# A change to a kernel

A Trainium2 kernel in Tile for eight cores. Each change is traced through the code before it is run; then its result is given, and at the end why.

## The inputs

From the reference program:

~~~python
D_MODEL = 1024
BATCH = 1
SEQ = 512
DEPTH = 2
GRID_W = 64
CTX_LEN = 256
N_MIXERS = 2
N_MLA_LAYERS = (DEPTH + N_MIXERS - 1) // N_MIXERS
N_POOL_LAYERS = DEPTH // N_MIXERS
MLA_HEADS = 8
QK_NOPE_DIM = 128
QK_ROPE_DIM = 64
V_HEAD_DIM = 128
Q_LORA_RANK = 384
KV_LORA_RANK = 256
MLA_IN_DIM = Q_LORA_RANK + KV_LORA_RANK + QK_ROPE_DIM
ROPE_THETA = 10000.0
Q_BLOCK = 128
POOL_WINDOWS = (2, 4, 8, 16)
N_POOL_GROUPS = 4
POOL_GROUP_DIM = D_MODEL // N_POOL_GROUPS
PEER_HEADS = 8
PEER_N_KEYS = 128
PEER_N_EXPERTS = PEER_N_KEYS * PEER_N_KEYS
PEER_QUERY_DIM = 256
PEER_HALF = PEER_QUERY_DIM // 2
PEER_TOPK = 16
PEER_BLOCK = 128
LN_EPS = 1e-5
RMS_EPS = 1e-6
DEEPNORM_ALPHA = (2.0 * DEPTH) ** 0.25
DEEPNORM_BETA = (8.0 * DEPTH) ** -0.25
N_MOD = 6
kernel_name = "hybrid_mla_pool_peer_prefix_dit"
~~~

The reference program's inputs, by name, type and shape, before any split over the cores:

~~~text
x: bfloat16 [1, 512, 1024]
c: bfloat16 [1, 1024]
ctx: bfloat16 [1, 256, 1024]
c_ctx: bfloat16 [1024]
w_mod: bfloat16 [2, 1024, 6144]
b_mod: bfloat16 [2, 6144]
ln_g: bfloat16 [2, 2, 1024]
ln_b: bfloat16 [2, 2, 1024]
mla_w_in: bfloat16 [1, 1024, 704]
mla_q_norm: bfloat16 [1, 384]
mla_kv_norm: bfloat16 [1, 256]
mla_w_uq: bfloat16 [1, 384, 1536]
mla_w_ukv: bfloat16 [1, 256, 2048]
mla_w_o: bfloat16 [1, 1024, 1024]
pool_w_in: bfloat16 [1, 1024, 1024]
pool_w_grp: bfloat16 [1, 4, 256, 256]
pool_scale: bfloat16 [1, 1024]
pool_w_out: bfloat16 [1, 1024, 1024]
peer_w_q: bfloat16 [2, 1024, 2048]
peer_k1: bfloat16 [2, 8, 128, 128]
peer_k2: bfloat16 [2, 8, 128, 128]
peer_u: bfloat16 [2, 16384, 1024]
peer_v: bfloat16 [2, 16384, 1024]
~~~

## The kernel

This version passes the check below.

~~~python
import numpy as np
from concourse import bass, mybir
from concourse.masks import make_identity
AF = mybir.ActivationFunctionType
OP = mybir.AluOpType
AX = mybir.AxisListType
BF = mybir.dt.bfloat16
F32 = mybir.dt.float32
I32 = mybir.dt.int32
GRP = [list(range(8))]
KB = 1024
ALPHA = (2.0 * 2) ** 0.25
CORES = ("core_a", "core_b", "hbm")
def input_shard_spec():
    return {
        "x": (None, CORES, None),
        "ctx": (None, CORES, None),
        "mla_w_uq": (None, None, CORES),
        "mla_w_ukv": (None, None, CORES),
        "peer_u": (None, CORES, None),
        "peer_v": (None, CORES, None),
    }
def _rope_tables():
    rows_n = 512 // 64
    row = np.repeat(np.arange(rows_n), 64).astype(np.float32)
    col = np.tile(np.arange(64), rows_n).astype(np.float32)
    freqs = (10000.0 ** (-np.arange(16, dtype=np.float32) / 16)).astype(np.float32)
    ang = np.concatenate([row[:, None] * freqs, col[:, None] * freqs], axis=-1).astype(np.float32)
    return np.cos(ang).astype(np.float32), np.sin(ang).astype(np.float32)
def _tables():
    cos, sin = _rope_tables()
    kt = np.zeros((8, 128, 96), np.float32)
    kt[:, 0:64, 64:] = 2.0
    for r in range(8):
        c, s = 2 * cos[64 * r:64 * r + 64].T, 2 * sin[64 * r:64 * r + 64].T
        kt[r, :, :64] = np.concatenate([c, c, s, s], axis=0)
    qt = np.concatenate([cos.T, cos.T, sin.T, sin.T], axis=0).astype(np.float32)
    full = np.zeros((4, 512, 512), np.float32)
    for g, w in enumerate((2, 4, 8, 16)):
        for t in range(512):
            lo, hi = max(t - w // 2, 0), min(t + w // 2, 512)
            full[g, lo:hi, t] += 1.0 / (hi - lo)
            full[g, t, t] -= 1.0
    own = np.zeros((8, 128, 256), np.float32)
    hA0 = np.zeros((8, 128, 256), np.float32)
    hA1 = np.zeros((8, 128, 256), np.float32)
    hB = np.zeros((8, 64, 256), np.float32)
    hC = np.zeros((8, 64, 256), np.float32)
    for r in range(8):
        for g in range(4):
            blk = full[g][:, 64 * r:64 * r + 64]
            o = blk[64 * r:64 * r + 64]
            own[r, 0:64, g * 64:g * 64 + 64] = o
            own[r, 64:128, g * 64:g * 64 + 64] = o
            for q in range(8):
                if q == r:
                    continue
                first = blk[64 * q:64 * q + 8]
                last = blk[64 * q + 56:64 * q + 64]
                hA0[r, q * 16:q * 16 + 8, g * 64:g * 64 + 64] = last
                hA1[r, q * 16 + 8:q * 16 + 16, g * 64:g * 64 + 64] = first
                hB[r, q * 8:q * 8 + 8, g * 64:g * 64 + 64] = first
                hC[r, q * 8:q * 8 + 8, g * 64:g * 64 + 64] = last
    x0 = np.concatenate([own[:, 0:64], hB], axis=1)
    x1 = np.concatenate([hC, own[:, 64:128]], axis=1)
    pb = np.concatenate([x0, x1, hA0, hA1], axis=2)
    pair = np.zeros((128, 128), np.float32)
    for p in range(128):
        for q in range(128):
            if p % 64 == q % 64:
                pair[p, q] = 0.5
    iota7 = np.broadcast_to(np.arange(128, dtype=np.int32)[None], (128, 128)).copy()
    return kt, qt, pb, pair, iota7
def kernel(tc, ins, outs):
    nc = tc.nc
    V, S, P, T = nc.vector, nc.scalar, nc.gpsimd, nc.tensor
    kt_np, qt_np, pb_np, pair_np, iota7_np = _tables()
    ktab = nc.inline_tensor(kt_np, name="ktab")
    qtab = nc.inline_tensor(qt_np, name="qtab")
    pbtab = nc.inline_tensor(pb_np, name="pbtab")
    pairtab = nc.inline_tensor(pair_np, name="pairtab")
    iotatab = nc.inline_tensor(iota7_np, name="iotatab")
    eyetab = nc.inline_tensor(np.eye(128, dtype=np.float32), name="eyetab")
    pid = nc.gpsimd.partition_id()
    from contextlib import ExitStack
    st = ExitStack()
    R = st.enter_context(tc.sbuf_pool(name="R", bufs=1))
    SP_ = st.enter_context(tc.sbuf_pool(name="small", bufs=1))
    PS = st.enter_context(tc.psum_pool(name="ps", bufs=4))
    ET = mybir.EngineType
    st.enter_context(tc.manual_schedule(engines={ET.PE, ET.Activation, ET.DVE, ET.SP, ET.Pool}))
    SYNC = mybir.DependencyInfo(mybir.DependencyClass.Sync, mybir.DependencyReason.DATA)
    def rt(shape, dt, off, name):
        return R.tile(shape, dt, offset=off, name=name)
    def sm(shape, dt, name, **kw):
        return SP_.tile(shape, dt, name=name, **kw)
    def psA(shape=(128, 512), dt=F32, name="psa"):
        return PS.tile(list(shape), dt, tag="a", name=name)
    def psT(shape=(128, 512), dt=F32, name="pst"):
        return PS.tile(list(shape), dt, tag="t", name=name)
    dma = nc.sync.dma_start
    chain = []
    def bulk(out, in_, after=None, depth=3):
        i = dma(out=out, in_=in_)
        if len(chain) >= depth:
            tc.add_manual_dep(i.ins, chain[-depth].ins.name, SYNC)
        if after is not None:
            tc.add_manual_dep(i.ins, after.ins.name, SYNC)
        chain.append(i)
        return i
    def bcast(out, src, **kw):
        with tc.collective(replica_groups=GRP, shared_outs=[out], sems=1) as cc:
            inc = cc.remote_dma_broadcast_einops(out, src, remote_sem=cc.sems[0], **kw)
            cc.wait_inc(cc.sems[0], inc, acquire=[out])
    oA, oB, oC, oD, oF, oG, oH, oI, oJ, oK = [k * KB for k in (0, 32, 64, 96, 112, 128, 144, 160, 168, 172)]
    def newton(y, b, nh, steps, wide):
        for _ in range(steps):
            if wide:
                V.tensor_mul(b, y, y)
                V.tensor_mul(b, b, nh)
            else:
                V.scalar_tensor_tensor(out=b, in0=y, scalar=nh, in1=y, op0=OP.mult, op1=OP.mult)
            V.scalar_tensor_tensor(out=y, in0=b, scalar=1.5, in1=y, op0=OP.add, op1=OP.mult)
    def rsqrt(out, x, sign, eps, w, steps):
        a = SP_.tile([128, w], F32, tag=f"rsa{w}", name="rsa")
        b = SP_.tile([128, w], F32, tag=f"rsb{w}", name="rsb")
        nh = SP_.tile([128, w], F32, tag=f"rsc{w}", name="rsc")
        V.tensor_scalar(out=a[:], in0=x, scalar1=sign, scalar2=eps, op0=OP.mult, op1=OP.add)
        V.tensor_scalar(out=nh[:], in0=x, scalar1=-0.5 * sign, scalar2=-0.5 * eps, op0=OP.mult, op1=OP.add)
        V.tensor_scalar(out=b[:].bitcast(I32), in0=a[:].bitcast(I32), scalar1=1, scalar2=None, op0=OP.logical_shift_right)
        V.tensor_scalar(out=out.bitcast(I32), in0=b[:].bitcast(I32), scalar1=-1.0, scalar2=float(0x5F3759DF), op0=OP.mult, op1=OP.add)
        newton(out, b[:], nh[:], steps, w > 1)
    def warm_pe(n, ps_of=psT):
        ps = ps_of([128, 256], F32, "warmp")
        for _ in range(n):
            T.matmul(ps[:], lhsT=idb[:], rhs=idf[:].bitcast(BF), start=True, stop=True)
    idb = sm([128, 128], BF, "idb")
    idf = sm([128, 128], F32, "idf")
    pairm = sm([128, 128], F32, "pairm")
    iob = sm([128, 128], BF, "iob")
    onesf = sm([128, 128], F32, "onesf")
    V.memset(onesf[:], 1.0)
    onesb = sm([128, 128], BF, "onesb")
    V.memset(onesb[:], 1.0)
    rows = sm([77, 128], BF, "rows")
    rowsb = rt([96, 128], BF, oJ + 2 * KB, "rowsb")
    cc_t = sm([128, 2, 8], BF, "cc_t")
    warm = sm([128, 1], F32, "warm")
    V.memset(warm[:], 0.0)
    nc.scalar.dma_start(out=cc_t[:, 0, :], in_=ins["c"].rearrange("o (p k) -> p (o k)", k=8))
    nc.scalar.dma_start(out=cc_t[:, 1, :], in_=ins["c_ctx"].rearrange("(p k) -> p k", k=8))
    nc.scalar.dma_start(out=idf[:], in_=eyetab[:, :])
    S.activation(warm[:], warm[:], AF.Exp)
    pid_s = nc.sync.partition_id()
    wsrc = ins["w_mod"].rearrange("i (p k) n -> i p k n", k=8)
    wm0a = rt([128, 8, 256], BF, oK, "wm0a")
    for k in range(0, 8, 4):
        dma(out=wm0a[:, k:k + 4, :], in_=wsrc[0][:, k:k + 4, bass.ds(pid_s * 256, 256)])
    x96 = rt([96, 1024], BF, oI, "x96")
    dma(out=x96[0:64, :], in_=ins["x"][0])
    dma(out=x96[64:96, :], in_=ins["ctx"][0])
    dma(out=rowsb[:], in_=ins["b_mod"].rearrange("i (k p) -> (i k) p", p=128))
    w_in = rt([128, 8, 704], BF, oG, "w_in")
    wisrc = ins["mla_w_in"][0].rearrange("(k p) n -> p k n", p=128)
    for k in range(0, 8, 2):
        bulk(w_in[:, k:k + 2, :], wisrc[:, k:k + 2, :], depth=2)
    dma(out=rows[0:32, :], in_=ins["ln_g"].rearrange("i j (k p) -> (i j k) p", p=128))
    dma(out=rows[32:64, :], in_=ins["ln_b"].rearrange("i j (k p) -> (i j k) p", p=128))
    dma(out=rows[64:67, :], in_=ins["mla_q_norm"].rearrange("o (k p) -> (o k) p", p=128))
    dma(out=rows[67:69, :], in_=ins["mla_kv_norm"].rearrange("o (k p) -> (o k) p", p=128))
    dma(out=rows[69:77, :], in_=ins["pool_scale"].rearrange("o (k p) -> (o k) p", p=128))
    xb = rt([128, 512], BF, oJ, "xb")
    dma(out=xb[0:64, :], in_=ins["x"][0][:, 0:512])
    dma(out=xb[64:128, :], in_=ins["x"][0][:, 512:1024])
    dma(out=pairm[:], in_=pairtab[:, :])
    wm0b = rt([128, 8, 512], BF, oF, "wm0b")
    for k in range(0, 8, 2):
        bulk(wm0b[:, k:k + 2, :], wsrc[0][:, k:k + 2, bass.ds(2048 + pid_s * 512, 512)], depth=2)
    ktb = rt([128, 96], F32, oG + 14976, "ktb")
    P.dma_start(out=ktb[:], in_=ktab[bass.ds(pid, 1), :, :].rearrange("o p f -> (o p) f"))
    uqr = rt([128, 3, 192], BF, oG + 11264, "uqr")
    ukv = rt([128, 2, 256], BF, oG + 12416, "ukv")
    qtb = rt([128, 512], F32, oB + 30720, "qtb")
    iota7 = sm([128, 128], I32, "iota7")
    P.iota(iob[:], [[1, 128]], base=0, channel_multiplier=0, allow_small_or_imprecise_dtypes=True)
    ex = sm([128, 2, 8], F32, "ex")
    sil = sm([128, 2, 8], F32, "sil")
    silT = sm([128, 8, 4], BF, "silT")
    S.activation(ex[:], cc_t[:], AF.Exp, scale=-1.0)
    V.tensor_scalar(out=ex[:], in0=ex[:], scalar1=1.0, scalar2=1e38, op0=OP.add, op1=OP.min)
    V.reciprocal(ex[:], ex[:])
    V.tensor_mul(sil[:], ex[:], cc_t[:])
    for q in range(2):
        V.tensor_copy(silT[:, :, 2 * q], sil[:, q, :])
        V.tensor_tensor(out=silT[:, :, 2 * q + 1], in0=sil[:, q, :], in1=silT[:, :, 2 * q], op=OP.subtract)
    V.tensor_copy(idb[:], idf[:])
    def modulation_mm(wm, n, nq, ps_of=psA):
        ps = ps_of([128, n, 2 * nq], F32, "mps")
        for j in range(n):
            for k in range(8):
                T.matmul(ps[:, j, :], lhsT=wm[:, k, j * 128:(j + 1) * 128], rhs=silT[:, k, 0:2 * nq], start=(k == 0), stop=(k == 7))
        return ps
    def modulation(ps, n, nq, bias, name, send=True):
        loc = sm([128, n, 2 * nq], F32, f"modl4{name}")
        modl = sm([128, n, nq], F32, f"modl{name}")
        V.tensor_copy(loc[:], ps[:])
        lv = loc[:].rearrange("p j (q h) -> p j q h", h=2)
        V.tensor_add(modl[:], lv[:, :, :, 0], lv[:, :, :, 1])
        allm = sm([128, 8, n, nq], F32, f"moda{name}")
        ex_ = (allm[:].rearrange("p r j q -> p r (j q)"), modl[:].rearrange("p j q -> p (j q)"))
        if send:
            bcast(*ex_, repeat="R p f -> S p R f")
        av = allm[:].rearrange("p r j q -> p (r j) q")
        def finish():
            V.tensor_tensor(out=av, in0=av, in1=bias.unsqueeze(2).to_broadcast([128, 8 * n, nq]), op=OP.add)
        return (av, finish) if send else (av, finish, ex_)
    psmA = modulation_mm(wm0a, 2, 2)
    xT = psT([128, 8, 64], BF, "xT")
    cT = psT([128, 8, 32], BF, "cT")
    for k in range(8):
        T.transpose(xT[:, k, :], x96[0:64, k * 128:(k + 1) * 128], idb[0:64, 0:64])
        T.transpose(cT[:, k, :], x96[64:96, k * 128:(k + 1) * 128], idb[64:96, 64:96])
    cols = sm([128, 77], F32, "cols")
    bcol = sm([128, 96], F32, "bcol")
    bps = psT([128, 96], BF, "bps")
    T.transpose(bps[:], rowsb[:], idb[0:96, 0:96])
    lng = lambda i, j: cols[:, (i * 2 + j) * 8:(i * 2 + j) * 8 + 8]
    lnb = lambda i, j: cols[:, 32 + (i * 2 + j) * 8:32 + (i * 2 + j) * 8 + 8]
    qg = cols[:, 64:67]
    kvg = cols[:, 67:69]
    psc = cols[:, 69:77]
    modA, finA = modulation(psmA, 2, 2, bcol[:, 0:16], "a")
    V.tensor_copy(bcol[:], bps[:])
    V.tensor_scalar(out=bcol[:, 8:16], in0=bcol[:, 8:16], scalar1=1.0, scalar2=None, op0=OP.add)
    ax = sm([128, 512], F32, "ax")
    hxf = rt([128, 8, 64], F32, oB + 15360, "hxf")
    hcf = rt([128, 8, 32], F32, oB + 17408, "hcf")
    hxh = rt([128, 8, 96], BF, oB + 18432, "hxh")
    hxl = rt([128, 8, 96], BF, oB + 19968, "hxl")
    warm_pe(18, psA)
    finA()
    for kh in range(2):
        ks = slice(kh * 4, kh * 4 + 4)
        for k in range(kh * 4, kh * 4 + 4):
            V.tensor_scalar(out=hxf[:, k, :], in0=xT[:, k, :], scalar1=modA[:, 8 + k, 0:1], scalar2=modA[:, k, 0:1], op0=OP.mult, op1=OP.add)
            S.activation(hcf[:, k, :], cT[:, k, :], AF.Identity, scale=modA[:, 8 + k, 1:2], bias=modA[:, k, 1:2])
        V.tensor_copy(hxh[:, ks, 0:64], hxf[:, ks, :])
        S.copy(hxh[:, ks, 64:96], hcf[:, ks, :])
    for kh in range(2):
        ks = slice(kh * 4, kh * 4 + 4)
        V.tensor_sub(hxl[:, ks, 0:64], hxf[:, ks, :], hxh[:, ks, 0:64])
        P.tensor_sub(hxl[:, ks, 64:96], hcf[:, ks, :], hxh[:, ks, 64:96])
    wkr = rt([128, 8, 128], BF, oF + 12 * KB, "wkr")
    V.tensor_copy(wkr[:, :, 0:64], w_in[:, :, 640:704])
    V.tensor_scalar(out=wkr[:, :, 64:96], in0=w_in[:, :, 672:704], scalar1=-1.0, scalar2=None, op0=OP.mult)
    V.tensor_copy(wkr[:, :, 96:128], w_in[:, :, 640:672])
    zkv = [psA([128, 96], F32, f"zkv{j}") for j in range(2)]
    zkr = psA([128, 96], F32, "zkr")
    zcq = psA([128, 3, 64], F32, "zcq")
    for hl, hx_ in enumerate((hxh, hxl)):
        for k in range(8):
            a = dict(start=(hl == 0 and k == 0), stop=(hl == 1 and k == 7))
            for j in range(2):
                T.matmul(zkv[j][:], lhsT=w_in[:, k, 384 + j * 128:512 + j * 128], rhs=hx_[:, k, :],
                         **a)
            T.matmul(zkr[:], lhsT=wkr[:, k, :], rhs=hx_[:, k, :], **a)
    for j in range(3):
        for hl, hx_ in enumerate((hxh, hxl)):
            for k in range(8):
                T.matmul(zcq[:, j, :], lhsT=w_in[:, k, j * 128:j * 128 + 128], rhs=hx_[:, k, 0:64],
                         start=(hl == 0 and k == 0), stop=(hl == 1 and k == 7))
    cps = psT([128, 77], BF, "cps")
    T.transpose(cps[:], rows[:], idb[0:77, 0:77])
    V.tensor_copy(cols[:], cps[:])
    dma(out=uqr[:], in_=ins["mla_w_uq"][0].rearrange("(k p) n -> p k n", p=128))
    uqx = rt([128, 3, 256], BF, oG + 13440, "uqx")
    sqk = rt([128, 2, 96], F32, oB + 21504, "sqk")
    sqq = rt([128, 3, 64], F32, oB + 22272, "sqq")
    rkq = rt([128, 160], F32, oB + 23040, "rkq")
    krt = rt([128, 96], F32, oB + 23680, "krt")
    kvs = rt([128, 2, 3, 96], BF, oB + 24576, "kvs")
    cqs = rt([128, 2, 3, 64], BF, oB + 25728, "cqs")
    kvf = rt([128, 2, 96], F32, oB + 26496, "kvf")
    cqf = rt([128, 3, 64], F32, oB + 27648, "cqf")
    for j in range(2):
        S.activation(sqk[:, j, :], zkv[j][:], AF.Square, scale=256.0 ** -0.5)
    V.tensor_mul(krt[:], zkr[:], ktb[:])
    S.activation(sqq[:], zcq[:], AF.Square, scale=384.0 ** -0.5)
    ssk = psT([128, 160], F32, "ssk")
    krd = psT([128, 96], F32, "krd")
    for j in range(2):
        T.matmul(ssk[:, 0:96], lhsT=onesf[:], rhs=sqk[:, j, :], start=(j == 0), stop=(j == 1))
    T.matmul(krd[:], lhsT=pairm[:], rhs=krt[:], start=True, stop=True)
    for j in range(3):
        T.matmul(ssk[:, 96:160], lhsT=onesf[:], rhs=sqq[:, j, :], start=(j == 0), stop=(j == 2))
    psmB = modulation_mm(wm0b, 4, 1, psT)
    S.copy(kvs[:, 0, 2, :], krd[:])
    rsqrt(rkq[:], ssk[:], 1.0, 1e-6, 160, 2)
    for j in range(2):
        V.scalar_tensor_tensor(out=kvf[:, j, :], in0=zkv[j][:], scalar=kvg[:, j:j + 1], in1=rkq[:, 0:96], op0=OP.mult, op1=OP.mult)
    S.copy(kvs[:, 0, 0:2, :], kvf[:])
    V.tensor_sub(kvs[:, 1, 2, :], krd[:], kvs[:, 0, 2, :])
    for j in range(3):
        V.scalar_tensor_tensor(out=cqf[:, j, :], in0=zcq[:, j, :], scalar=qg[:, j:j + 1], in1=rkq[:, 96:160], op0=OP.mult, op1=OP.mult)
    V.tensor_sub(kvs[:, 1, 0:2, :], kvf[:], kvs[:, 0, 0:2, :])
    S.copy(cqs[:, 0], cqf[:])
    V.tensor_sub(cqs[:, 1], cqf[:], cqs[:, 0])
    S.mul(ax[:], xb[:], ALPHA)
    modB, finB, exB = modulation(psmB, 4, 1, bcol[:, 16:48], "b", send=False)
    V.tensor_copy(uqx[:, :, 0:192], uqr[:])
    V.tensor_scalar(out=uqx[:, :, 192:224], in0=uqr[:, :, 160:192], scalar1=-1.0, scalar2=None, op0=OP.mult)
    V.tensor_copy(uqx[:, :, 224:256], uqr[:, :, 128:160])
    kva = rt([128, 8, 2, 3, 96], BF, oB, "kva")
    cqa = rt([128, 8, 2, 3, 64], BF, oB + 9216, "cqa")
    with tc.collective(replica_groups=GRP, shared_outs=[kva[:], cqa[:], exB[0]], sems=3) as cc:
        todo = ((kva[:].rearrange("p r h j t -> p r (h j t)"), kvs[:].rearrange("p h j t -> p (h j t)")),
                (cqa[:].rearrange("p r h j t -> p r (h j t)"), cqs[:].rearrange("p h j t -> p (h j t)")), exB)
        incs = [cc.remote_dma_broadcast_einops(o, i_, remote_sem=cc.sems[q], repeat="R p f -> S p R f") for q, (o, i_) in enumerate(todo)]
        for q, o in enumerate((kva[:], cqa[:], exB[0])):
            cc.wait_inc(cc.sems[q], incs[q], acquire=[o])
    dma(out=ukv[:], in_=ins["mla_w_ukv"][0].rearrange("(k p) n -> p k n", p=128))
    dma(out=qtb[:], in_=qtab[:, :])
    dma(out=iota7[:], in_=iotatab[:, :])
    def load_kraw(i, off):
        t = rt([128, 2, 8, 128], BF, off, f"kraw{i}")
        for u_, nm in enumerate(("peer_k1", "peer_k2")):
            bulk(t[:, u_], ins[nm][i].rearrange("h n c -> (h n) c").rearrange("(p j) c -> p j c", j=8))
        return t
    def load_wq(i):
        t = rt([128, 8, 2048], BF, oC, f"wq{i}")
        src = ins["peer_w_q"][i].rearrange("(k p) n -> p k n", p=128)
        for m in range(2):
            for k in range(8):
                bulk(t[:, k, m * 1024:(m + 1) * 1024], src[:, k, m * 1024:(m + 1) * 1024])
        return t
    def load_V(i):
        t = rt([128, 16, 1024], BF, oB, f"V{i}")
        src = ins["peer_v"][i].rearrange("(c p) d -> p c d", p=128)
        for c in range(16):
            bulk(t[:, c, :], src[:, c, :])
        return t
    def stage_U(i, c, off):
        raw = rt([128, 1024], BF, off, f"uraw{i}_{c}")
        bulk(raw[:], ins["peer_u"][i].rearrange("(c p) d -> p c d", p=128)[:, c, :])
        return raw
    def turn_U(i, c, raw, act):
        turn_copy(i, c, turn_mm(raw), act)
    def turn_mm(raw):
        ps = psT([128, 8, 128], BF, "uTp")
        for k in range(8):
            T.transpose(ps[:, k, :], raw[:, k * 128:(k + 1) * 128], idb[:])
        return ps
    def turn_copy(i, c, ps, act):
        if act:
            S.copy(uTs[i][c][:], ps[:])
        else:
            V.tensor_copy(uTs[i][c][:], ps[:])
    def make_kT(i, kraw):
        kT = rt([128, 2, 8, 128], BF, oJ, f"kT{i}")
        for u_ in range(2):
            ps = psT([128, 8, 128], BF, "kTp")
            for j in range(8):
                T.transpose(ps[:, j, :], kraw[:, u_, j, :], idb[:])
            V.tensor_copy(kT[:, u_].rearrange("p h (m j) -> p j (h m)", j=8), ps[:])
        return kT
    uTs = {i: [rt([128, 8, 128], BF, oA + c * 2 * KB, f"uT{i}_{c}") for c in range(16)] for i in range(1)}
    raws = {}
    for c in range(8):
        raws[c] = stage_U(0, c, oD + c * 2 * KB)
    w_o = rt([128, 8, 1024], BF, oH, "w_o")
    wosrc = ins["mla_w_o"][0].rearrange("(k p) n -> p k n", p=128)
    for k in range(8):
        bulk(w_o[:, k, :], wosrc[:, k, :])
    kraw0 = load_kraw(0, oI + 2048)
    wq0 = load_wq(0)
    wm1 = rt([128, 8, 768], BF, oF, "wm1")
    for k in range(0, 8, 2):
        bulk(wm1[:, k:k + 2, :], wsrc[1][:, k:k + 2, bass.ds(pid_s * 768, 768)])
    def stage_more():
        for c in range(8, 16):
            raws[c] = stage_U(0, c, oD + (c - 8) * 2 * KB)
    def diag(col8, name):
        d = SP_.tile([128, 8, 128], BF, tag="diag", name=name)
        for k in range(8):
            V.tensor_scalar(out=d[:, k, :], in0=idb[:], scalar1=col8[:, k], scalar2=None, op0=OP.mult)
        return d
    def gate_diag(col8, name):
        d = rt([128, 2, 8, 128], BF, oA + 24 * KB, name + "d")
        lo = sm([128, 8], F32, name + "l")
        hi = sm([128, 8], BF, name + "h")
        V.tensor_copy(hi[:], col8[:, :, 0])
        V.tensor_sub(lo[:], col8[:, :, 0], hi[:])
        for k in range(8):
            V.tensor_scalar(out=d[:, 0, k, :], in0=idb[:], scalar1=col8[:, k], scalar2=None, op0=OP.mult)
        return d, lo
    def gate_low(dl):
        d, lo = dl
        for k in range(8):
            S.activation(d[:, 1, k, :], idb[:], AF.Copy, scale=lo[:, k:k + 1])
        return d
    def gate_rows(d, name):
        g = rt([128, 1024], F32, oA + 28 * KB, name)
        for h in range(2):
            ps = psT([128, 512], F32, "gps")
            for q in range(2):
                T.matmul(ps[:], lhsT=onesb[:], rhs=d[:, q, h * 4:h * 4 + 4, :], start=(q == 0), stop=(q == 1))
            S.copy(g[:, h * 512:h * 512 + 512], ps[:])
        return g
    def residual_mm(ps):
        T.matmul(ps[:], lhsT=idf[:], rhs=ax[:], start=True, stop=False, skip_group_check=True)
    def ln_rows(i, j):
        g = SP_.tile([128, 512], BF, tag="lnrow", name=f"lng{i}{j}", bufs=4)
        b = SP_.tile([128, 512], BF, tag="lnrow", name=f"lnb{i}{j}", bufs=4)
        for t, nm in ((g, "ln_g"), (b, "ln_b")):
            for h in range(2):
                dma(out=t[h * 64:h * 64 + 64, :], in_=ins[nm][i, j:j + 1, h * 512:h * 512 + 512].to_broadcast([64, 512]))
        return g, b
    def normalise(v, u, fill=None, extra=None, final=None):
        st6 = SP_.tile([128, 6], F32, tag="st6", name="st6", bufs=2)
        mv = SP_.tile([128, 2], F32, tag="mv", name="mv", bufs=2)
        V.bn_stats(st6[:], v[:])
        V.bn_aggr(mv[:], st6[:])
        V.scalar_tensor_tensor(out=mv[:, 1:2], in0=mv[:, 0:1], scalar=mv[:, 0:1], in1=mv[:, 1:2], op0=OP.mult, op1=OP.add)
        ps = psT([128, 2], F32, "lnp")
        T.matmul(ps[:], lhsT=pairm[:], rhs=mv[:], start=True, stop=True)
        if fill:
            fill()
        var = SP_.tile([128, 1], F32, tag="var", name="var", bufs=2)
        rstd = SP_.tile([128, 1], F32, tag="rstd", name="rstd", bufs=2)
        mean = SP_.tile([128, 1], F32, tag="mean", name="mean", bufs=2)
        V.tensor_copy(mean[:], ps[:, 0:1])
        V.scalar_tensor_tensor(out=var[:], in0=mean[:], scalar=mean[:], in1=ps[:, 1:2], op0=OP.mult, op1=OP.subtract)
        if final:
            V.scalar_tensor_tensor(out=u[:], in0=v[:], scalar=mean[:], in1=final[0][:], op0=OP.subtract, op1=OP.mult)
        rsqrt(rstd[:], var[:], -1.0, 1e-5, 1, 2)
        if final:
            V.scalar_tensor_tensor(out=final[2][:], in0=u[:], scalar=rstd[:], in1=final[1][:], op0=OP.mult, op1=OP.add)
            return
        for o in ([u] if extra is None else [extra, u]):
            V.tensor_scalar(out=o[:], in0=v[:], scalar1=mean[:], scalar2=rstd[:], op0=OP.subtract, op1=OP.mult)
    def residual(u, g, b):
        V.scalar_tensor_tensor(out=ax[:], in0=u[:], scalar=ALPHA, in1=g[:], op0=OP.mult, op1=OP.mult)
        V.scalar_tensor_tensor(out=ax[:], in0=b[:], scalar=ALPHA, in1=ax[:], op0=OP.mult, op1=OP.add)
    for c in range(4):
        turn_U(0, c, raws[c], c % 2 == 0)
    warm_pe(8)
    knh = rt([128, 8, 96], BF, oB + 21504, "knh")
    knl = rt([128, 8, 96], BF, oB + 23040, "knl")
    vv = rt([96, 8, 128], BF, oB + 24576, "vv")
    for half in range(2):
        ps = psA([128, 4, 96], F32, "kps")
        n = 0
        for hl in range(2):
            for kk in range(2):
                T.matmul(ps[:], lhsT=ukv[:, kk, 0:128], rhs=kva[:, half * 4:half * 4 + 4, hl, kk, :], start=(n == 0), stop=(n == 3))
                n += 1
        S.copy(knh[:, half * 4:half * 4 + 4, :], ps[:])
        V.tensor_sub(knl[:, half * 4:half * 4 + 4, :], ps[:], knh[:, half * 4:half * 4 + 4, :])
    finB()
    mod0 = dict(g1=modB[:, 0:8], sh2=modB[:, 8:16], sc2=modB[:, 16:24], g2=modB[:, 24:32])
    gd0 = gate_low(gate_diag(mod0["g1"], "gr0"))
    qnh = rt([128, 512], BF, oB + 15360, "qnh")
    qnl = rt([128, 512], BF, oB + 16384, "qnl")
    qrh = rt([128, 512], BF, oB + 17408, "qrh")
    qrl = rt([128, 512], BF, oB + 18432, "qrl")
    qrf = rt([128, 512], F32, oB + 19456, "qrf")
    for part in (0, 1):
        ps = psA([128, 8, 64], F32, "qps")
        n = 0
        for hl in range(2):
            for kk in range(3):
                T.matmul(ps[:], lhsT=uqx[:, kk, part * 128:(part + 1) * 128], rhs=cqa[:, :, hl, kk, :], start=(n == 0), stop=(n == 5))
                n += 1
        pf = ps[:].rearrange("p r t -> p (r t)")
        if part == 0:
            S.copy(qnh[:], pf)
            V.tensor_sub(qnl[:], pf, qnh[:])
        else:
            V.tensor_mul(qrf[:], pf, qtb[:])
            S.copy(qrh[:], qrf[:])
            V.tensor_sub(qrl[:], qrf[:], qrh[:])
    gr0 = gate_rows(gd0, "gr0")
    for h in range(7):
        P.tensor_mul(w_o[:, h, :], w_o[:, h, :], gr0[:])
    scale = 192.0 ** -0.5
    PT = rt([96, 8, 512], BF, oG, "PT")
    oT = rt([128, 512], BF, oB + 28672, "oT")
    mx = sm([128, 4], F32, "mx")
    sme = sm([128, 8], F32, "sme")
    rsum = sm([128, 4], F32, "rsum")
    ops = psT([128, 512], F32, "ops")
    Pts = {}
    def v_proj():
        for half in range(2):
            ps = psT([96, 4, 128], F32, "vps")
            for r in range(4):
                for kk in range(2):
                    T.matmul(ps[:, r, :], lhsT=kva[:, half * 4 + r, 0, kk, :], rhs=ukv[:, kk, 128:256], start=(kk == 0), stop=(kk == 1))
            S.copy(vv[:, half * 4:half * 4 + 4, :], ps[:])
    Ss, m2s = {}, {}
    def att_mm(t):
        q0 = t * 128
        Ss[t] = [psA([128, 4, 96], F32, f"s{t}{b}") for b in range(2)]
        for pairs in (((qnh, 0), (qnh, 1), (qnl, 0)), ((qrh, 2), (qrh, 3), (qrl, 2))):
            for b in range(2):
                for n, (ql, kh) in enumerate(pairs):
                    rhs = {0: knh[:, b * 4:b * 4 + 4, :], 1: knl[:, b * 4:b * 4 + 4, :],
                           2: kva[:, b * 4:b * 4 + 4, 0, 2, :], 3: kva[:, b * 4:b * 4 + 4, 1, 2, :]}[kh]
                    T.matmul(Ss[t][b][:], lhsT=ql[:, q0:q0 + 128], rhs=rhs, start=(ql is qnh and n == 0), stop=(ql is qrl))
    def att_max(t):
        m2 = sm([128, 2], F32, f"m2_{t}")
        for b in range(2):
            V.reduce_max(m2[:, b:b + 1], Ss[t][b][:].rearrange("p r t -> p (r t)"), axis=AX.X)
        V.tensor_scalar(out=mx[:, t:t + 1], in0=m2[:, 0:1], scalar1=m2[:, 1:2], scalar2=-scale, op0=OP.max, op1=OP.mult)
    def att_exp(t):
        Pts[t] = rt([128, 8, 96], BF, oF + 12 * KB + 1536 * (t % 2), f"Pt{t}")
        for b in range(2):
            S.activation(Pts[t][:, b * 4:b * 4 + 4, :], Ss[t][b][:], AF.Exp, bias=mx[:, t:t + 1], scale=scale,
                         accum_out=sme[:, t * 2 + b:t * 2 + b + 1])
    def att_norm(t):
        V.tensor_add(rsum[:, t:t + 1], sme[:, t * 2:t * 2 + 1], sme[:, t * 2 + 1:t * 2 + 2])
        V.reciprocal(rsum[:, t:t + 1], rsum[:, t:t + 1])
        V.tensor_scalar(out=Pts[t][:], in0=Pts[t][:], scalar1=rsum[:, t:t + 1], scalar2=None, op0=OP.mult)
    pps = {}
    def att_turn(t):
        pps[t] = psT([96, 8, 128], BF, "pp")
        for r in range(8):
            T.transpose(pps[t][:, r, :], Pts[t][:, r, :], idb[:])
    def att_copy(t):
        q0 = t * 128
        V.tensor_copy(PT[:, 0:4, q0:q0 + 128], pps[t][:, 0:4, :])
        S.copy(PT[:, 4:8, q0:q0 + 128], pps[t][:, 4:8, :])
    def att_out(t):
        q0 = t * 128
        for r in range(8):
            T.matmul(ops[:, q0:q0 + 128], lhsT=vv[:, r, :], rhs=PT[:, r, q0:q0 + 128], start=(r == 0), stop=(r == 7))
        S.copy(oT[:, q0:q0 + 128], ops[:, q0:q0 + 128])
    att_mm(0); att_max(0); att_exp(0)
    att_mm(1)
    att_max(1); att_norm(0); att_exp(1)
    att_mm(2); att_turn(0); v_proj(); att_max(2); att_copy(0); att_exp(2); att_norm(1)
    att_mm(3); att_out(0); att_turn(1); att_max(3); att_copy(1); att_exp(3); att_norm(2)
    t4 = turn_mm(raws[4])
    att_out(1); att_turn(2); att_copy(2); att_norm(3)
    turn_copy(0, 4, t4, True)
    att_out(2); att_turn(3); att_copy(3)
    t5 = turn_mm(raws[5])
    att_out(3)
    turn_copy(0, 5, t5, True)
    stage_more()
    V.tensor_mul(w_o[:, 7, :], w_o[:, 7, :], gr0[:])
    yps = psA([128, 512], F32, "yps")
    residual_mm(yps)
    oTa = rt([128, 8, 64], BF, oF + 15 * KB, "oTa")
    bcast(oTa[:], oT[:], rearrange="R p (S t) -> S p R t", sizes={"S": 8})
    kT0 = []
    turn_U(0, 6, raws[6], True)
    kT0.append(make_kT(0, kraw0))
    turn_U(0, 7, raws[7], True)
    warm_pe(6)
    for half in range(2):
        for h in range(8):
            T.matmul(yps[half * 64:half * 64 + 64, :], lhsT=oTa[:, h, :], rhs=w_o[:, h, half * 512:half * 512 + 512],
                     start=False, stop=(h == 7), skip_group_check=True)
    Vs = {0: load_V(0)}
    ut = sm([128, 512], F32, "ut")
    def fill_ln0():
        turn_U(0, 8, raws[8], True)
        turn_U(0, 9, raws[9], True)
        warm_pe(14)
    normalise(yps, ut, fill_ln0)
    NG = 2
    TG = 64 // NG
    def peer(i, mod, wq, kT, lnr, hooks):
        A = sm([128, 8], F32, f"hA{i}")
        B = sm([128, 8], F32, f"hB{i}")
        tp = [psT([128, 2, 64], F32, f"utp{q}") for q in range(4)]
        for q in range(4):
            for u_ in range(2):
                j = (q % 2) * 2 + u_
                hs = slice(q // 2 * 64, q // 2 * 64 + 64)
                T.transpose(tp[q][:, u_, :], ut[hs, j * 128:(j + 1) * 128], idf[hs, hs])
        warm_pe(6, psA)
        V.tensor_scalar(out=A[:], in0=mod["sc2"][:, :, 0], scalar1=1.0, scalar2=None, op0=OP.add)
        V.tensor_mul(B[:], lnb(i, 0), A[:])
        V.tensor_add(B[:], B[:], mod["sh2"][:, :, 0])
        V.tensor_mul(A[:], lng(i, 0), A[:])
        hT = SP_.tile([128, 8, 64], BF, tag="hT", name=f"hT{i}")
        for h in range(2):
            for u_ in range(2):
                k = h * 4 + u_
                S.activation(hT[:, k, :], tp[h * 2][:, u_, :], AF.Identity, scale=A[:, k:k + 1], bias=B[:, k:k + 1])
                k = h * 4 + 2 + u_
                V.tensor_scalar(out=hT[:, k, :], in0=tp[h * 2 + 1][:, u_, :], scalar1=A[:, k:k + 1], scalar2=B[:, k:k + 1], op0=OP.mult, op1=OP.add)
        hTa = [rt([128, 8, 4, 64], BF, oI + h * 4 * KB, f"hTa{i}{h}") for h in range(2)]
        with tc.collective(replica_groups=GRP, shared_outs=[h_[:] for h_ in hTa], sems=2) as cc:
            incs = [cc.remote_dma_broadcast_einops(hTa[h][:].rearrange("p r k t -> p r (k t)"), hT[:, h * 4:h * 4 + 4, :].rearrange("p k t -> p (k t)"),
                                                   remote_sem=cc.sems[h], repeat="R p f -> S p R f") for h in range(2)]
            for h in range(2):
                cc.wait_inc(cc.sems[h], incs[h], acquire=[hTa[h][:]])
        qT = rt([128, 16, 64], BF, oF + 12 * KB, f"qT{i}")
        for half in range(2):
            ps = psA([128, 8, 64], F32, "pqps")
            for m in range(8):
                for k in range(8):
                    mm = half * 8 + m
                    T.matmul(ps[:, m, :], lhsT=wq[:, k, mm * 128:(mm + 1) * 128], rhs=hT[:, k, :], start=(k == 0), stop=(k == 7))
            S.copy(qT[:, half * 8:half * 8 + 8, :], ps[:])
        sE = rt([128, 4, 2, 128], F32, oG, f"sE{i}")
        for b in range(2):
            ps = psA([128, 2, 2, 128], F32, "sps")
            for pr in range(2):
                for hh in range(2):
                    for u_ in range(2):
                        head = (b * 2 + pr) * 2 + hh
                        T.matmul(ps[hh * 64:hh * 64 + 64, pr, u_, :], lhsT=qT[:, head * 2 + u_, :], rhs=kT[:, u_, head, :],
                                 start=True, stop=True)
            V.scalar_tensor_tensor(out=sE[:, b * 2:b * 2 + 2].rearrange("p a u n -> p (a u) n").bitcast(I32),
                                   in0=ps[:].rearrange("p a u n -> p (a u) n").bitcast(I32), scalar=-128,
                                   in1=iota7[:].unsqueeze(1).to_broadcast([128, 4, 128]),
                                   op0=OP.bitwise_and, op1=OP.bitwise_or)
        ge = rt([128, 16, 8, 64], BF, oC, f"ge{i}")
        iorep = rt([128, 128, 16], BF, oG + 12 * KB, f"iorep{i}")
        P.iota(iorep[:], [[1, 128], [0, 16]], base=0, channel_multiplier=0, allow_small_or_imprecise_dtypes=True)
        def u_chunk(c):
            hooks.get(c, lambda: None)()
            ps = psA([128, 8, 64], F32, "ups")
            for k in range(8):
                T.matmul(ps[:], lhsT=uTs[i][c][:, k, :], rhs=hTa[k // 4][:, :, k % 4, :], start=(k == 0), stop=(k == 7))
            S.activation(ge[:, c], ps[:], AF.Gelu)
        for c in range(3):
            u_chunk(c)
        tv = sm([128, 4, 2, 16], F32, "tv")
        for pr in range(4):
            srs = [rt([128, 128], F32, oG + 8 * KB + 512 * u_, f"sr{i}_{pr}{u_}") for u_ in range(2)]
            for u_ in range(2):
                V.max(tv[:, pr, u_, 0:8], sE[:, pr, u_, :])
            for u_ in range(2):
                V.match_replace(out=srs[u_][:], in_to_replace=tv[:, pr, u_, 0:8], in_values=sE[:, pr, u_, :], imm_value=-3e38)
            for u_ in range(2):
                V.max(tv[:, pr, u_, 8:16], srs[u_][:])
        ti = sm([128, 4, 2, 16], I32, "ti")
        tvi = tv[:].bitcast(I32)
        V.tensor_scalar(out=ti[:, :, 0, :], in0=tvi[:, :, 0, :], scalar1=127, scalar2=7, op0=OP.bitwise_and, op1=OP.logical_shift_left)
        V.tensor_scalar(out=ti[:, :, 1, :], in0=tvi[:, :, 1, :], scalar1=127, scalar2=None, op0=OP.bitwise_and)
        cd = rt([128, 4, 66], F32, oG + 4096, f"cd{i}")
        ci = rt([128, 4, 66], I32, oG + 6144, f"ci{i}")
        for (o, n1, n2, a0, b0) in ((0, 4, 4, 0, 0), (16, 2, 12, 0, 4), (40, 12, 2, 4, 0), (64, 1, 1, 2, 4), (65, 1, 1, 4, 2)):
            for dst, src, op in ((cd, tv, OP.add), (ci, ti, OP.bitwise_or)):
                V.tensor_tensor(out=dst[:, :, o:o + n1 * n2].rearrange("p a (x y) -> p a x y", x=n1),
                                in0=src[:, :, 0, a0:a0 + n1].unsqueeze(3).to_broadcast([128, 4, n1, n2]),
                                in1=src[:, :, 1, b0:b0 + n2].unsqueeze(2).to_broadcast([128, 4, n1, n2]), op=op)
        cdi = cd[:].bitcast(I32)
        V.scalar_tensor_tensor(out=cdi, in0=cdi, scalar=-16384, in1=ci[:], op0=OP.bitwise_and, op1=OP.bitwise_or)
        top = sm([128, 4, 16], F32, "top")
        srs = [rt([128, 66], F32, oG + 9 * KB + 288 * pr, f"sr2{i}_{pr}") for pr in range(4)]
        for pr in range(4):
            V.max(top[:, pr, 0:8], cd[:, pr, :])
        for pr in range(4):
            V.match_replace(out=srs[pr][:], in_to_replace=top[:, pr, 0:8], in_values=cd[:, pr, :], imm_value=-3e38)
        for pr in range(4):
            V.max(top[:, pr, 8:16], srs[pr][:])
        tf = top[:].rearrange("p a j -> p (a j)").bitcast(I32)
        sel = sm([128, 3, 64], BF, "sel")
        kk_i = sm([128, 2, 64], I32, "kk_i")
        V.tensor_scalar(out=kk_i[:, 0, :], in0=tf, scalar1=16383, scalar2=7, op0=OP.bitwise_and, op1=OP.logical_shift_right)
        V.tensor_scalar(out=kk_i[:, 1, :], in0=tf, scalar1=127, scalar2=None, op0=OP.bitwise_and)
        V.tensor_copy(sel[:, 0:2, :], kk_i[:])
        ex_ = sm([128, 4, 16], F32, "ex_")
        sm4 = sm([128, 4], F32, "sm4")
        V.tensor_sub(ex_[:], top[:], top[:, :, 0:1].to_broadcast([128, 4, 16]))
        S.activation(ex_[:], ex_[:], AF.Exp)
        u_chunk(3)
        u_chunk(4)
        V.tensor_reduce(out=sm4[:], in_=ex_[:], axis=AX.X, op=OP.add)
        V.reciprocal(sm4[:], sm4[:])
        V.tensor_mul(sel[:, 2, :].rearrange("p (a j) -> p a j", a=4), ex_[:], sm4[:].unsqueeze(2).to_broadcast([128, 4, 16]))
        jp = psT([128, 3, 64], BF, "jp")
        for q in range(3):
            for hh in range(2):
                T.transpose(jp[hh * 64:hh * 64 + 64, q, :], sel[hh * 64:hh * 64 + 64, q, :], idb[hh * 64:hh * 64 + 64, hh * 64:hh * 64 + 64])
        jT = sm([128, 3, 64], BF, "jT")
        V.tensor_copy(jT[:], jp[:])
        Gr = [rt([128, 8, 16, TG], BF, oC + 16 * KB + g * (16 // NG) * KB, f"Gr{i}_{g}") for g in range(NG)]
        Gs = [rt([128, 8, 16, TG], BF, oD + g * (16 // NG) * KB, f"Gs{i}_{g}") for g in range(NG)]
        def onehots(b):
            O1 = rt([128, 128, 16], BF, oF + (b % 2) * 8 * KB, f"O1_{i}_{b}")
            O2 = rt([128, 128, 16], BF, oF + (b % 2) * 8 * KB + 4 * KB, f"O2_{i}_{b}")
            at = lambda q: jT[:, q, b * 16:b * 16 + 16].unsqueeze(1).to_broadcast([128, 128, 16])
            V.tensor_tensor(out=O2[:], in0=iorep[:], in1=at(1), op=OP.is_equal)
            V.tensor_mul(O2[:, 0:96, :], O2[:, 0:96, :], at(2)[:, 0:96, :])
            P.tensor_mul(O2[:, 96:128, :], O2[:, 96:128, :], at(2)[:, 96:128, :])
            V.tensor_tensor(out=O1[:], in0=iorep[:], in1=at(0), op=OP.is_equal)
            return O1, O2
        def dense(b, O):
            O1, O2 = O
            g, bb = b * 16 // TG, (b * 16) % TG
            Gv = Gs[g][:].rearrange("p s i t -> p (s i) t")
            for q in range(4):
                ps = psT([128, 4, 128], F32, "gps_")
                for t in range(4):
                    T.matmul(ps[:, t, :], lhsT=O2[:, :, q * 4 + t], rhs=O1[:, :, q * 4 + t], start=True, stop=True)
                S.copy(Gv[:, :, bb + q * 4:bb + q * 4 + 4], ps[:].rearrange("p t i -> p i t"))
        def swap(g):
            bcast(Gr[g][:].rearrange("p r i t -> p r (i t)"), Gs[g][:].rearrange("p s i t -> p s (i t)"), rearrange="R p S f -> S p R f")
        def weigh(g, c):
            V.tensor_mul(ge[:, c, :, g * TG:(g + 1) * TG], ge[:, c, :, g * TG:(g + 1) * TG], Gr[g][:, :, c, :])
        u_chunk(5)
        O = [onehots(0)]
        O.append(onehots(1))
        u_chunk(6)
        u_chunk(7)
        dense(0, O[0])
        O.append(onehots(2))
        u_chunk(8)
        dense(1, O[1])
        swap(0)
        O.append(onehots(3))
        u_chunk(9)
        dense(2, O[2])
        u_chunk(10)
        dense(3, O[3])
        swap(1)
        dg = diag(mod["g2"], f"dg{i}")
        residual(ut, *lnr)
        if "mod" in hooks:
            hooks["mod"]()
        for c in range(11, 16):
            u_chunk(c)
        for c in range(16):
            for g in range(NG):
                weigh(g, c)
        if "post" in hooks:
            hooks["post"]()
        Vt = Vs[i]
        yT = rt([128, 8, 512], BF, oH, f"yT{i}")
        out_ps = psT([128, 512], F32, "pyps")
        residual_mm(out_ps)
        pieces = [(0, 1), (2, 3), (4, 5), (6,), (7,)]
        rxs = {}
        def v_piece(kp):
            ks = pieces[kp]
            n = len(ks)
            rxs[kp] = rt([128, 8, n, 64], BF, oH + 8 * KB + ks[0] * KB, f"rx{i}_{kp}")
            for k in ks:
                ps = psA([128, 512], F32, "vps_")
                for c in range(16):
                    T.matmul(ps[:], lhsT=Vt[:, c, k * 128:(k + 1) * 128], rhs=ge[:, c].rearrange("p r t -> p (r t)"),
                             start=(c == 0), stop=(c == 15))
                S.copy(yT[:, k, :], ps[:])
            bcast(rxs[kp][:], yT[:, ks[0]:ks[0] + n, :], rearrange="R p k (S t) -> S p R k t", sizes={"S": 8})
        def merge(kp):
            n = len(pieces[kp])
            ys = SP_.tile([128, n, 64], BF, tag=f"ys{n}", name=f"ys{i}_{kp}", bufs=2)
            with nc.allow_low_precision(reason="summed in f32, rounded once"):
                V.tensor_reduce(out=ys[:], in_=rxs[kp][:].rearrange("p r k t -> p k t r"), axis=AX.X, op=OP.add)
            for k2, k in enumerate(pieces[kp]):
                h, j = k // 4, k % 4
                T.matmul(out_ps[h * 64:h * 64 + 64, j * 128:(j + 1) * 128], lhsT=ys[:, k2, :], rhs=dg[:, k, :],
                         start=False, stop=True, skip_group_check=True)
        def merge_pe(kp):
            for k2, k in enumerate(pieces[kp]):
                h, j = k // 4, k % 4
                for r in range(8):
                    T.matmul(out_ps[h * 64:h * 64 + 64, j * 128:(j + 1) * 128], lhsT=rxs[kp][:, r, k2, :], rhs=dg[:, k, :],
                             start=False, stop=(r == 7), skip_group_check=True)
        for kp in range(5):
            v_piece(kp)
            if 0 < kp < 4:
                merge(kp - 1)
            if "mid" in hooks:
                hooks["mid"](kp)
        merge(3)
        if "tail" in hooks:
            hooks["tail"]()
        merge_pe(4)
        return out_ps
    lnr = ln_rows(0, 0)
    mods = {}
    def hook_turn(c):
        return lambda: turn_U(0, c, raws[c], True)
    hooks = {}
    for c in range(6):
        hooks[c] = hook_turn(c + 10)
    h2 = hooks[2]
    hooks[2] = lambda: (h2(), mods.update(ps=modulation_mm(wm1, 6, 1)))
    def mod_late():
        m, fin = modulation(mods["ps"], 6, 1, bcol[:, 48:96], "l")
        fin()
        mods["m"] = dict(sc1=m[:, 8:16], g1=m[:, 16:24], sh2=m[:, 24:32], sc2=m[:, 32:40], g2=m[:, 40:48])
    hooks["mod"] = mod_late
    late = {}
    def fetch1():
        late["pgr"] = rt([128, 4, 2, 256], BF, oK, "pgr")
        bulk(late["pgr"][:], ins["pool_w_grp"][0].rearrange("g (u p) d -> p g u d", p=128))
        late["pw_in"] = rt([128, 8, 1024], BF, oG, "pw_in")
        late["pw_out"] = rt([128, 8, 1024], BF, oF, "pw_out")
        for nm, key in (("pool_w_in", "pw_in"), ("pool_w_out", "pw_out")):
            src = ins[nm][0].rearrange("(k p) n -> p k n", p=128)
            for k in range(8):
                bulk(late[key][:, k, :], src[:, k, :])
        late["kraw"] = load_kraw(1, oK + 6 * KB)
        for c in range(16):
            raws[16 + c] = stage_U(1, c, oC + 16 * KB + c * 2 * KB)
    def mid0(kp):
        if kp == 0:
            late["gd1"] = gate_diag(mods["m"]["g1"], "gr1")
        if kp == 1:
            late["gr1"] = gate_rows(gate_low(late["gd1"]), "gr1")
        if kp in (1, 2):
            for k in range(4 * kp - 4, 4 * kp):
                P.tensor_mul(late["pw_out"][:, k, :], late["pw_out"][:, k, :], late["gr1"][:])
    def tail0():
        uTs[1] = [rt([128, 8, 128], BF, oA + c * 2 * KB, f"uT1_{c}") for c in range(16)]
        for c in range(3):
            turn_U(1, c, raws[16 + c], c % 2)
    hooks["post"] = fetch1
    hooks["mid"] = mid0
    hooks["tail"] = tail0
    pbt = rt([128, 1024], BF, oK + 4 * KB, "pbt")
    P.dma_start(out=pbt[:], in_=pbtab[bass.ds(pid, 1), :, :].rearrange("o p f -> (o p) f"))
    yp = peer(0, mod0, wq0, kT0[0], lnr, hooks)
    mod1 = mods["m"]
    lnr = ln_rows(0, 1)
    X0 = rt([128, 512], BF, oI + 6144, "X0")
    X1 = SP_.tile([128, 512], BF, tag="hT", name="X1")
    hA_ = rt([128, 512], BF, oI + 7168, "hA_")
    ub = rt([128, 512], BF, oI + 5120, "ub")
    def fill_ln1():
        for c in range(3, 6):
            turn_U(1, c, raws[16 + c], True)
        warm_pe(12)
    normalise(yp, ut, fill_ln1, ub)
    wq1 = load_wq(1)
    with tc.collective(replica_groups=GRP, shared_outs=[hA_[:], X0[64:128, :], X1[0:64, :]], sems=3) as cc:
        todo = ((hA_[:], ub[56:72, :]), (X0[64:128, :], ub[0:8, :]), (X1[0:64, :], ub[120:128, :]))
        incs = [cc.remote_dma_broadcast_einops(o, i_, remote_sem=cc.sems[q], repeat="R p f -> S (R p) f") for q, (o, i_) in enumerate(todo)]
        for q, (o, i_) in enumerate(todo):
            cc.wait_inc(cc.sems[q], incs[q], acquire=[o])
    V.tensor_copy(X0[0:64, :], ub[0:64, :])
    S.copy(X1[64:128, :], ub[64:128, :])
    Vs[1] = load_V(1)
    kT1 = []
    pc = sm([128, 8], F32, "pc")
    V.tensor_scalar(out=pc[:], in0=mod1["sc1"][:, :, 0], scalar1=1.0, scalar2=None, op0=OP.add)
    V.tensor_mul(pc[:], pc[:], lng(0, 1))
    for c in range(6, 8):
        turn_U(1, c, raws[16 + c], c % 2)
    warm_pe(4)
    residual(ut, *lnr)
    pT = rt([128, 8, 4, 64], BF, oI, "pT")
    for k in range(8):
        h, j = k // 4, k % 4
        ps = psA([128, 256], F32, "plps")
        js = slice(j * 128, (j + 1) * 128)
        T.matmul(ps[:], lhsT=(X1 if h else X0)[:, js], rhs=pbt[:, h * 256:h * 256 + 256], start=True, stop=False)
        T.matmul(ps[:], lhsT=hA_[:, js], rhs=pbt[:, 512 + h * 256:768 + h * 256], start=False, stop=True)
        if k % 2:
            V.tensor_scalar(out=pT[:, k].rearrange("p g t -> p (g t)"), in0=ps[:], scalar1=pc[:, k:k + 1], scalar2=None, op0=OP.mult)
        else:
            S.activation(pT[:, k].rearrange("p g t -> p (g t)"), ps[:], AF.Copy, scale=pc[:, k:k + 1])
    yps1 = psT([128, 512], F32, "yps1")
    residual_mm(yps1)
    kT1.append(make_kT(1, late["kraw"]))
    zgT = rt([128, 8, 64], BF, oI + 4096, "zgT")
    y1T = rt([128, 8, 64], BF, oI + 5120, "y1T")
    pw_in, pgr, pw_out = late["pw_in"], late["pgr"], late["pw_out"]
    ps = psA([128, 8, 64], F32, "zgps")
    for c in range(8):
        for k in range(8):
            T.matmul(ps[:, c, :], lhsT=pw_in[:, k, c * 128:(c + 1) * 128], rhs=pT[:, k, c // 2, :], start=(k == 0), stop=(k == 7))
    S.copy(zgT[:], ps[:])
    ps = psA([128, 8, 64], F32, "y1ps")
    for c in range(8):
        g, dc = c // 2, c % 2
        for u_ in range(2):
            T.matmul(ps[:, c, :], lhsT=pgr[:, g, u_, dc * 128:(dc + 1) * 128], rhs=zgT[:, 2 * g + u_, :], start=(u_ == 0), stop=(u_ == 1))
    V.tensor_mul(y1T[:], ps[:], psc.unsqueeze(2).to_broadcast([128, 8, 64]))
    for half in range(2):
        for c in range(8):
            T.matmul(yps1[half * 64:half * 64 + 64, :], lhsT=y1T[:, c, :], rhs=pw_out[:, c, half * 512:half * 512 + 512],
                     start=False, stop=(c == 7), skip_group_check=True)
    lnr = ln_rows(1, 0)
    def fill_ln2():
        for c in range(8, 11):
            turn_U(1, c, raws[16 + c], True)
        warm_pe(12)
    normalise(yps1, ut, fill_ln2)
    lnf = ln_rows(1, 1)
    yp = peer(1, mod1, wq1, kT1[0], lnr, {c: (lambda c=c: turn_U(1, 11 + c, raws[27 + c], True)) for c in range(5)})
    fo = SP_.tile([128, 512], BF, tag="hT", name="fo")
    normalise(yp, ut, final=(lnf[0], lnf[1], fo))
    fins = [rt([64, 8, 512], BF, oI, "fin0"), rt([64, 8, 512], BF, oF, "fin1")]
    with tc.collective(replica_groups=GRP, shared_outs=[f[:] for f in fins], sems=2) as cc:
        incs = [cc.remote_dma_broadcast_einops(fins[h][:], fo[h * 64:h * 64 + 64, :], remote_sem=cc.sems[h], repeat="R p f -> S p R f") for h in range(2)]
        for h in range(2):
            cc.wait_inc(cc.sems[h], incs[h], acquire=[fins[h][:]])
    for h in range(2):
        dma(out=outs[0][0].rearrange("(r t) d -> t r d", r=8)[:, :, h * 512:h * 512 + 512], in_=fins[h][:])
    st.close()
~~~

## The check

Each version is built for the chip and then run in the instruction-level simulator with its race detector on. The run must end, and the outputs must be finite and agree with the reference within bounds. A version can fail by a data race, a semaphore race, a deadlock, NaN or inf, wrong values, a read of memory that it has not written, or a refusal by the build. The simulator fills memory that was never written with NaN and refuses most reads of bytes that still belong to an earlier tile. Tile gives a tile its slot at its first write; tiles of one tag take their slots in the order in which the code first writes them, while other ready work may be reordered; a deadlock over slots is found when the kernel is built.

## Change 1, to the kernel above

~~~diff
--- before.py
+++ after.py
@@ -373,9 +373,6 @@
         bulk(w_o[:, k, :], wosrc[:, k, :])
     kraw0 = load_kraw(0, oI + 2048)
     wq0 = load_wq(0)
-    wm1 = rt([128, 8, 768], BF, oF, "wm1")
-    for k in range(0, 8, 2):
-        bulk(wm1[:, k:k + 2, :], wsrc[1][:, k:k + 2, bass.ds(pid_s * 768, 768)])
     def stage_more():
         for c in range(8, 16):
             raws[c] = stage_U(0, c, oD + (c - 8) * 2 * KB)
@@ -548,6 +545,9 @@
     att_out(3)
     turn_copy(0, 5, t5, True)
     stage_more()
+    wm1 = rt([128, 8, 768], BF, oF, "wm1")
+    for k in range(0, 8, 2):
+        bulk(wm1[:, k:k + 2, :], wsrc[1][:, k:k + 2, bass.ds(pid_s * 768, 768)])
     V.tensor_mul(w_o[:, 7, :], w_o[:, 7, :], gr0[:])
     yps = psA([128, 512], F32, "yps")
     residual_mm(yps)
@@ -556,8 +556,7 @@
     kT0 = []
     turn_U(0, 6, raws[6], True)
     kT0.append(make_kT(0, kraw0))
-    turn_U(0, 7, raws[7], True)
-    warm_pe(6)
+    warm_pe(8)
     for half in range(2):
         for h in range(8):
             T.matmul(yps[half * 64:half * 64 + 64, :], lhsT=oTa[:, h, :], rhs=w_o[:, h, half * 512:half * 512 + 512],
@@ -565,9 +564,8 @@
     Vs = {0: load_V(0)}
     ut = sm([128, 512], F32, "ut")
     def fill_ln0():
-        turn_U(0, 8, raws[8], True)
-        turn_U(0, 9, raws[9], True)
-        warm_pe(14)
+        turn_U(0, 7, raws[7], True)
+        warm_pe(17)
     normalise(yps, ut, fill_ln0)
     NG = 2
     TG = 64 // NG
@@ -780,10 +778,9 @@
     def hook_turn(c):
         return lambda: turn_U(0, c, raws[c], True)
     hooks = {}
-    for c in range(6):
-        hooks[c] = hook_turn(c + 10)
-    h2 = hooks[2]
-    hooks[2] = lambda: (h2(), mods.update(ps=modulation_mm(wm1, 6, 1)))
+    for c in range(8):
+        hooks[c] = hook_turn(c + 8)
+    hooks[8] = lambda: ( mods.update(ps=modulation_mm(wm1, 6, 1)))
     def mod_late():
         m, fin = modulation(mods["ps"], 6, 1, bcol[:, 48:96], "l")
         fin()
~~~

### Trace

1. The diff, hunk by hunk.
 - Hunk 1 removes the early `wm1` tile and its four loads on the SP queue.
 - Hunk 2 puts the same tile and loads after `stage_more()`: `oF`, 8·768·2 = 12288 bytes, so `oF`+0 to +12 KiB.
 - Hunk 3 removes `turn_U(0, 7, ...)` ahead of the `yps` matmuls; `warm_pe(6)` becomes `warm_pe(8)`. PSUM tag "t".
 - Hunk 4 makes `fill_ln0` turn chunk 7 instead of 8 and 9, and warm 17 times.
 - Hunk 5 makes hooks 0 to 7 turn chunks 8 to 15, and moves `modulation_mm(wm1, 6, 1)` from hook 2 to hook 8. Tag "a".

2. Hunks 1 and 2: who holds `oF`+0..12 KiB when the loads are issued? `wm0b` has 8·512·2 = 8 KiB at `oF`, last read by `modulation_mm(wm0b, 4, 1, psT)`, well before the attention. `wkr` and the `Pts` tiles begin at `oF + 12 * KB`, and `oTa` at +15 KiB, so none of them touches the range. `wsrc` and `pid_s` are still in scope, and column range `pid_s * 768` is unchanged. The load side closes on these addresses.

3. Hunk 2 on the SP queue: can the `wm1` loads stall for ever behind `stage_more`? `raws[8+k]` occupies the bytes of `raws[k]` at `oD + k*2 KiB`. `raws[14]` therefore waits for the reads of `raws[6]`, and `raws[15]` for those of `raws[7]`. Both reads come later in the code than `stage_more()`. In the passing kernel `turn_U(0, 6, raws[6], True)` also stands after `stage_more()`, and it yields correct values there, so a placed tile's first write waits until the earlier tile at those bytes has had its last reader.

4. Hunks 3 and 4: chunk 7 is now transposed in `fill_ln0`, after the `lnp` matmul, which needs `bn_stats` of `yps`, which needs `oTa` and `w_o`. `w_o` was loaded long before `stage_more`. `oTa` comes from `bcast`, and the queue that issues its descriptors is not in the printed lines. If that were SP, it would sit behind `raws[15]`; the passing order kept turn 7 ahead of the wait on `oTa`. No verdict is rested on this point. If the broadcast is off SP, PE reaches turn 7, `raws[15]` loads, then `wm1`, then `load_V(0)`.

5. Hunk 5, chunk turning: is `uTs[0][c]` written before each `u_chunk(c)`? Chunks 0 to 3, 4, 5 and 6 are turned before the `yps` matmuls, 7 in `fill_ln0`, and hook c turns chunk c+8. First trip: hook 0 turns 8 and `u_chunk(0)` reads chunk 0. Middle: hook 4 turns 12, whose bytes `oA`+24 KiB held `gr0d`, long consumed by `gate_rows`. Last: hook 7 turns 15, and `u_chunk(8)` needs chunk 8 from hook 0. Every chunk from 0 to 15 gets one writer ahead of its reader.

6. Hunk 5, the result of the modulation: `mods["ps"]` is set when `u_chunk(8)` runs, and `hooks["mod"]` reads it after `u_chunk(10)`. The name exists by then. Between them tag "a", with 4 buffers, takes the tile from hook 8 and the `ups` tiles of chunks 8, 9 and 10: four in all. `u_chunk(11)` comes after `mod_late` has copied `ps` out, so the ring does not close on itself. The shape [128, 6, 2] fp32 fits one bank.

7. Hunk 5, the moved read of `wm1`: what else lies at `oF` by `u_chunk(8)`? `onehots(b)` places
 `O1 = rt([128, 128, 16], BF, oF + (b % 2) * 8 * KB, ...)` and `O2` 4 KiB above it. Each is 128·16·2 = 4 KiB.
 - b = 0: O1 at `oF`+0..4 KiB, O2 at +4..8.
 - b = 1: O1 at +8..12, O2 at +12..16.
 - b = 2 again at +0..8.
 So `O1_0`, `O2_0` and `O1_1` lie on top of `wm1`.

8. The order in `peer(0)` is `u_chunk(5)`, `onehots(0)`, `onehots(1)`, `u_chunk(6)`, `u_chunk(7)`, `dense(0, O[0])`, `onehots(2)`, `u_chunk(8)`. Previously hook 2 read `wm1` inside `u_chunk(2)`, before any one-hot was written. Now its last reader, the matmuls with `lhsT=wm[:, k, j * 128:(j + 1) * 128]`, stands inside `u_chunk(8)`, behind three sets of one-hots in the code.

9. Could the one-hot write simply overwrite `wm1`, giving wrong values or a stale read? Step 3 shows the contrary: with `raws[14]` over `raws[6]` the later tile's write is held until the earlier tile's last read, even when that read comes later in the code. So `V.tensor_tensor(out=O2[:], in0=iorep[:], in1=at(1), ...)` of b = 0 on DVE waits for the 48 modulation matmuls on PE.

10. Can PE get to those matmuls? All five engines are listed in `tc.manual_schedule(engines=...)`, so PE is expected to keep the code's order; the Trainium skill's TensorE page adds that matmuls start and complete in program order, with only weight loads pulled ahead. In PE's stream `dense(0, O[0])` precedes hook 8. Its matmul `lhsT=O2[:, :, q * 4 + t], rhs=O1[:, :, q * 4 + t]` needs `O2_0` and `O1_0`, which DVE has not written. PE waits for DVE at `dense(0)`; DVE waits for PE at hook 8. No third engine can release either: SP's load of `wm1` finishes independently, and only the read side of that tile is outstanding. The cycle is closed on every schedule.

11. Ranking. Step 10's cycle is certain and stands on printed addresses and order. Step 4's possible stall behind `raws[15]` depends on an unseen issuing queue and, if real, is also a hang. Were the allocator to let the one-hots through, the failure would be a read of another tile's bytes, but the passing `raws[6]`/`raws[14]` pair speaks against that. The forecast is a deadlock between PE and DVE over the bytes at `oF`, found at the build or as a stopped simulation.

Verdict before the run: it deadlocks (chance of passing: 3 in 100).

### Result

The version deadlocked.

~~~text
concourse.bass_interp.DeadlockException: Deadlock detected!
Tile pw_in_1815 (needed by I-1817, InstDMACopy from kernel.py::104) is waiting for a slot of tag 'offset=131072 bytes=16384 bufs=1 align_bytes=32' of pool 'R' (bufs=1); live tiles on the bytes of that tag's free slots: iorep0_1250.
Tile O2_0_0_1464 (needed by I-1465, InstTensorTensor from kernel.py::688) is waiting for a slot of tag 'offset=118784 bytes=4096 bufs=1 align_bytes=32' of pool 'R' (bufs=1); live tiles on the bytes of that tag's free slots: wm1_906.
If tiles on the same bytes must be live at the same time, give one of them other bytes, for example with offset= or a larger ring window.
Core 0, ins I-1466, InstTensorTensor from kernel.py::689 deadlocked waiting for instruction I-1465, InstTensorTensor from kernel.py::688 to complete in instruction I-1466
Core 0, ins I-1467, InstTensorTensor from kernel.py::690 deadlocked waiting for instruction I-1465, InstTensorTensor from kernel.py::688 to complete in instruction I-1467
Core 0, ins I-1468, InstTensorTensor from kernel.py::691 deadlocked waiting for instruction I-1466, InstTensorTensor from kernel.py::689 to start in instruction I-1468
Core 0, ins I-1471, InstTensorTensor from kernel.py::688 deadlocked waiting for instruction I-1468, InstTensorTensor from kernel.py::691 to start in instruction I-1471
Core 0, ins I-1472, InstTensorTensor from kernel.py::689 deadlocked waiting for instruction I-1471, InstTensorTensor from kernel.py::688 to complete in instruction I-1472
Core 0, ins I-1473, InstTensorTensor from kernel.py::690 deadlocked waiting for instruction I-1471, InstTensorTensor from kernel.py::688 to complete in instruction I-1473
Core 0, ins I-1473, InstTensorTensor from kernel.py::690 deadlocked waiting for instruction I-1467, InstTensorTensor from kernel.py::690 to start in instruction I-1473
[cut]
~~~

## Trying a fix

Step 10 found this cycle. `O2_0_0_1464`, needed by I-1465, asks for 118784 = `oF` + 4096, held by `wm1_906`; `pw_in_1815` waits downstream on `iorep0_1250`. The `wm1` read has to precede `onehots(0)`; hook 5 is the last hook that does.

~~~diff
--- before.py
+++ after.py
@@ -781,5 +781,6 @@
     for c in range(8):
         hooks[c] = hook_turn(c + 8)
-    hooks[8] = lambda: ( mods.update(ps=modulation_mm(wm1, 6, 1)))
+    h5 = hooks[5]
+    hooks[5] = lambda: (h5(), mods.update(ps=modulation_mm(wm1, 6, 1)))
     def mod_late():
         m, fin = modulation(mods["ps"], 6, 1, bcol[:, 48:96], "l")
~~~

Hook 5 still turns chunk 13, then PE reads `wm1` before DVE reaches `onehots(0)`. The `mps` tile now holds one of four tag "a" slots through chunks 5 to 10, less long than in the passing kernel. The late loads wait for turn 7, which needs nothing from `wm1`. The message names no wait at `raws[15]`, so a second fault there, such as the stall of step 4, seems unlikely. Chance of passing: 92 in 100.

The patched version passed the check.

The run confirms that reading `wm1` at hook 5 cures the deadlock; the patched version was not run on a chip. "has to precede `onehots(0)`" is too strict: by step 3 the read need only precede `dense(0, O[0])` in PE's order, so hooks 6 and 7 are other places, untested. The patch keeps the late loads and gives up hook 8. No hunk was tested alone.

## Why change 1 failed

A placed tile's first write waits for the last reader of the earlier tile on its bytes, even where that reader stands later in the code; step 3 took this from `raws[6]` and `raws[14]`. PE may therefore read `wm1` late, but not behind a matmul that needs the waiting tile. Before the change, hook 2 read it ahead of every one-hot in the code, so `dense(0, O[0])` never stood in front.

On a chip. The build stops while the instructions are being ordered, so no program exists and nothing reaches a chip.

The trace in hindsight. The forecast was right, by the right cause. Steps 7 to 10 decided it and hold. Step 11's "found at the build or as a stopped simulation" left the place open; the build found it. Step 4's possible stall behind `raws[15]` is not the reported cycle, and the patched version keeps turn 7 in `fill_ln0` with `raws[15]` staged before the `oTa` broadcast, so it is no fault there. Steps 4 and 10 left the broadcast's queue and the manual order to inference. The printed lines of the message show code order held on the DVE and Pool; PE's lines are not among them, but the hang over `wm1` needs that order on PE too.

To carry over. When the last reader of an explicitly placed tile is moved later, list every tile first written later in the code on its bytes, and check that nothing the reader must wait for needs one of them, whether it stands ahead of the reader on its own engine or is reached through another engine.
